# A change to a kernel

A Trainium2 kernel in raw Bass. Each change is traced through the code before it is run; then its result is given, and at the end why.

## The inputs

From the reference program:

~~~python
D_MODEL = 1024
BATCH = 1
SEQ = 2048
DEPTH = 2
CHUNK = 64
HEAD_DIM = 64
RMS_EPS = 1e-6
ATTN_SCALE = HEAD_DIM ** -0.5
A_HEADS = 4
A_V_DIM = 2 * HEAD_DIM
A_QK = A_HEADS * 2 * HEAD_DIM
A_WIDTH = A_HEADS * A_V_DIM
A_Q_BLOCK = 128
B_HEADS = 8
B_KV_HEADS = 2
B_GROUP = B_HEADS // B_KV_HEADS
B_WIDTH = B_HEADS * HEAD_DIM
B_KV = B_KV_HEADS * HEAD_DIM
WINDOW = 128
WINDOW_CHUNKS = WINDOW // CHUNK
T5_BUCKETS = 32
T5_MAX_DIST = 128
C_HEADS = 16
C_WIDTH = C_HEADS * HEAD_DIM
C_LEFT_CHUNKS = 8
C_BAND = (C_LEFT_CHUNKS + 1) * CHUNK
C_REL_CLIP = 128
EVEN_SIZES = (A_QK, A_QK, A_WIDTH, A_WIDTH, B_WIDTH, B_KV, B_KV, B_WIDTH)
EVEN_IN = 2 * A_QK + 2 * A_WIDTH + 2 * B_WIDTH + 2 * B_KV
EVEN_OUT = A_WIDTH + B_WIDTH
ODD_IN = 4 * C_WIDTH
N_EVEN = (DEPTH + 1) // 2
N_ODD = DEPTH // 2
kernel_name = 'chunk_causal_hybrid_diffattn_swa_chunkattn'
_drawn_inputs = setup_inputs
def setup_inputs(seed: int = 0) -> dict:
    key = jax.random.key(seed)
    ks = jax.random.split(key, 12)
    def nrm(k, shape, scale):
        return jax.random.normal(k, shape, jnp.float32) * scale
    return {
        'x': nrm(ks[0], (BATCH, SEQ, D_MODEL), 1.0),
        'norm_g': 1.0 + nrm(ks[1], (DEPTH, D_MODEL), 0.02),
        'final_g': 1.0 + nrm(ks[2], (D_MODEL,), 0.02),
        't5_table': nrm(ks[3], (T5_BUCKETS, A_HEADS + B_HEADS), 0.2),
        'w_in_even': nrm(ks[4], (N_EVEN, D_MODEL, EVEN_IN), D_MODEL ** -0.5),
        'w_out_even': nrm(ks[5], (N_EVEN, EVEN_OUT, D_MODEL), EVEN_OUT ** -0.5),
        'lam_params': nrm(ks[6], (N_EVEN, 4, HEAD_DIM), 0.1),
        'subln_g': 1.0 + nrm(ks[7], (N_EVEN, A_V_DIM), 0.02),
        'sinks': nrm(ks[8], (N_EVEN, B_HEADS), 0.5),
        'w_in_odd': nrm(ks[9], (N_ODD, D_MODEL, ODD_IN), D_MODEL ** -0.5),
        'w_out_odd': nrm(ks[10], (N_ODD, C_WIDTH, D_MODEL), C_WIDTH ** -0.5),
        'c_rel_bias': nrm(ks[11], (N_ODD, C_HEADS, 2 * C_REL_CLIP + 1), 0.2),
    }
def setup_inputs(seed=0):
    import zlib
    import numpy as np
    out = dict(_drawn_inputs(seed))
    spreads = {}
    factors = {'norm_g': 4.019, 'final_g': 7.758, 'subln_g': 8.0, 'sinks': 64.0, 'c_rel_bias': 7.612}
    for name, (base, spread) in spreads.items():
        noise = np.random.default_rng([zlib.crc32(name.encode()), seed]).standard_normal(out[name].shape)
        drawn = base * np.exp(spread * noise) if base else spread * noise
        out[name] = jnp.asarray(drawn.astype(out[name].dtype))
    for name, factor in factors.items():
        out[name] = (out[name] * factor).astype(out[name].dtype)
    return out
~~~

## The kernel

This version passes the check below. Parts that the changes do not touch are left out, as marked.

~~~python
from contextlib import ExitStack
import concourse.bass as bass
from concourse import mybir
F32 = mybir.dt.float32
F32R = mybir.dt.float32r
ALU = mybir.AluOpType
ACT = mybir.ActivationFunctionType
AX = mybir.AxisListType
P = 128
SEQ, D = 2048, 1024
KC = D // P
TILES = SEQ // P
BLK = 512
NBLK = SEQ // BLK
TPB = BLK // P
HD = 64
EPS = 1e-6
SCALE = HD ** -0.5
A_HEADS, B_HEADS, B_GROUP, C_HEADS = 4, 8, 4, 16
BUCKETS, MAX_DIST = 32, 128
CLIP = 128
LAM_INIT = 0.2
MASKED = 1.0e30
# ... lines 24 to 29 stand in the diff
    half = BUCKETS // 2
# ... lines 31 to 51 left out
class Stage:
    def __init__(self, nc, ctx, name, before=None):
        self.nc, self.ctx, self.name, self.before = nc, ctx, name, before
        self.semaphores = []
    def clear_before(self, eng):
        for sem in self.before.semaphores if self.before else []:
            eng.sem_clear(sem)
    def sb(self, name, shape, dt=F32):
        return self.ctx.enter_context(self.nc.sbuf_tensor(f"{self.name}_{name}", shape, dt))
    def ps(self, name, shape):
        return self.ctx.enter_context(self.nc.psum_tensor(f"{self.name}_{name}", shape, F32))
    def sem(self, name):
        self.semaphores.append(self.ctx.enter_context(self.nc.semaphore(f"{self.name}_{name}")))
# ... lines 65 to 71 stand in the diff
        h_lo = st.sb("h_lo", [P, KC, SEQ], F32R)
        w_raw = st.sb("w_raw", [P, KC * WMAX])
        w_hi = st.sb("w_hi", [P, 2, KC * WMAX], F32R)
        w_lo = st.sb("w_lo", [P, 2, KC * WMAX], F32R)
        hi_out = st.sb("hi_out", [P, 2, BLK], F32R)
        lo_out = st.sb("lo_out", [P, 2, BLK], F32R)
        f_out = st.sb("f_out", [P, 2, BLK])
# ... lines 79 to 82 left out
        turned = [st.ps(f"turned{i}", [P, KC, P]) for i in range(2)]
# ... lines 84 to 87 left out
        norm = g_dram is not None
# ... lines 89 to 92 left out
        stored_a, stored_b = st.sems("stored_a", 2), st.sems("stored_b", 2)
        held_pool = st.sem("held_pool")
        if norm:
# ... lines 96 to 101 left out
            at += 2 * BUCKETS
# ... lines 103 to 110 stand in the diff
        for factor, turns, col, col_step, row, row_step, n in qk:
            groups.append((turns, [(("qk", factor), [(col + j * SLAB, col_step, min(SLAB, n * P - j * SLAB))],
                                    (row + j * SLAB, row_step)) for j in range((n + 1) // 2)]))
        for turns, col, col_step, row, row_step, n in gates:
# ... lines 115 to 175 left out
        def _(pool):
            st.clear_before(pool)
            def constants():
                nc.gpsimd.memset(keep["ident"][:, :], 0.0).then_inc(ident_set, 1)
# ... lines 180 to 189 stand in the diff
                    pool.wait_ge(w_lo_done, s + ds_ * turn)
# ... lines 191 to 209 left out
        def _(sp):
            def load_tables():
# ... lines 212 to 217 left out
                sp.dma_start(lam_sb, src["lam_params"].partition_broadcast(P)[:, 0]).then_inc(tables_loaded, 16)
                sp.dma_start(keep["sink"][:, :], src["sinks"].partition_broadcast(P)[:, 0]).then_inc(tables_loaded, 16)
            def store_rows():
# ... lines 221 to 228 stand in the diff
                    b, c = divmod(k, chunks)
                    rows = bass.ds(row + c * P + row_step * turn, P)
                    sp.wait_ge(act_done, v + 1 + du_ * turn)
                    sp.dma_start(qh[rows, b * BLK:(b + 1) * BLK], hi_out[:, buf, :].bitcast(F32)).then_inc(stored_a[buf], 16)
                    sp.wait_ge(dve_done, v + 1 + du_ * turn)
                    sp.dma_start(ql[rows, b * BLK:(b + 1) * BLK], lo_out[:, buf, :].bitcast(F32)).then_inc(stored_b[buf], 16)
                elif kind == "gate":
                    b, c = divmod(k, 2)
                    rows = bass.ds(row + c * P + row_step * turn, P)
                    sp.wait_ge(dve_done, v + 1 + du_ * turn)
                    for part, sem in enumerate((stored_a[buf], stored_b[buf])):
# ... lines 240 to 250 stand in the diff
                sp.dma_start(x_buf[t % 3], x_v[t]).then_inc(x_loaded[t % 3], 16)
                if norm and t == 0:
                    sp.dma_start(g_sb[:, :], g_dram.partition_broadcast(P)).then_inc(g_loaded, 16)
# ... lines 254 to 259 left out
            def body(slab, s, ds_, u, du_, turn, before):
                if s > 0:
                    for k in range(units_of(slab)):
# ... lines 263 to 273 stand in the diff
            n = KC * sum(p[2] for p in first[1])
# ... lines 275 to 331 left out
                chained(nc.vector.tensor_scalar(keep["sink"][:, :], keep["sink"][:, :], -1.0, None, ALU.mult))
                nc.vector.tensor_scalar(keep["sub_g"][:, :], sub_g, 1.0 - LAM_INIT, None, ALU.mult)
                dve.wait_ge(exps_set, 1)
                chained(nc.vector.tensor_tensor(keep["nlam"][:, :], edots[:, 1:2], edots[:, 0:1], ALU.subtract))
                chained(nc.vector.tensor_scalar(keep["nlam"][:, :], keep["nlam"][:, :], -LAM_INIT, None, ALU.add))
# ... lines 337 to 370 left out
        def _(pe):
# ... lines 372 to 379 left out
                    last = nc.tensor.transpose(turned[t % 2][:, c, :], x_buf[t % 3][:, c * P:(c + 1) * P], keep["ident"][:, :])
                last.then_inc(turned_done, 1)
            def body(slab, s, ds_, u, du_, turn, before):
                kind, parts, _ = slab
                n = sum(p[2] for p in parts)
                half = s % 2
                for k in range(units_of(slab)):
# ... lines 387 to 393 stand in the diff
                        pe.wait_ge(h_lo_done, (k // 2 + 1) * TPB)
# ... lines 395 to 399 left out
                    for c in range(KC):
                        if s == 0 and c % (KC // 2) == 1 and TPB + 2 * k < TILES:
                            transposes(TPB + 2 * k + c // (KC // 2))
                        for wt, ht in ((w_hi, h_hi), (w_hi, h_lo), (w_lo, h_hi)):
# ... lines 404 to 407 left out
                            else:
                                b, cc = divmod(k, n // P)
                                last = nc.tensor.matmul(acc[v % 4][:, :], wt[:, half, c * n + cc * P:c * n + (cc + 1) * P],
                                                        ht[:, c, b * BLK:(b + 1) * BLK], **flags)
# ... lines 412 to 420 stand in the diff
        k_sb = [[st.sb(f"k{b}{m}", [P, SEQ], F32R) for m in range(2)] for b in range(2)]
        q_sb = [[[st.sb(f"q{b}{m}{s}", [P, SEQ], F32R) for s in range(2)] for m in range(2)] for b in range(2)]
        v_sb = st.sb("v", [P, 2, TILES, P])
# ... lines 424 to 430 stand in the diff
        part_max = st.sb("part_max", [P, 2, 4])
# ... lines 432 to 437 left out
        logits = [st.ps(f"logits{i}", [P, BLK]) for i in range(RING)]
# ... lines 439 to 445 stand in the diff
            st.sem(x) for x in ("mean_done", "root_done", "norm_done", "norm_turned", "norm_out", "stored"))
        LOADS = 13
        steps = [(h, i) for h in range(A_HEADS) for i in range(TILES)]
        parts = {}
        part = 0
# ... lines 451 to 460 left out
        group = 0
        for g, (h, i) in enumerate(steps):
            turns[g] = []
            for at in range(0, i + 1, TPB):
                turns[g].append((group, at, min(TPB, i + 1 - at)))
# ... lines 466 to 474 stand in the diff
                    sp.wait_ge(pv_done, TILES * (h - 1))
# ... lines 476 to 490 stand in the diff
            sp.wait_ge(stored, 16 * A_HEADS)
        @block.gpsimd
# ... lines 493 to 500 stand in the diff
            def qk(g, m, k):
# ... lines 502 to 522 left out
                    last = nc.tensor.transpose(turned[n % 2][:, t * P:(t + 1) * P], prob[g % 2][0][:, (at + t) * P:(at + t + 1) * P], keep["ident"][:, :])
                last.then_inc(turned_done, 1)
            def pv(g, k):
# ... lines 526 to 532 left out
                for t in range(at, at + tiles):
# ... lines 534 to 543 stand in the diff
                for k in range(NBLK if g >= 2 else 0):
# ... lines 545 to 554 left out
                    last = nc.tensor.transpose(turned[n % 2][:, t * P:(t + 1) * P], out[:, n * TPB + t, :], keep["ident"][:, :])
                last.then_inc(norm_turned, 1)
        @block.vector
        def _(dve):
# ... lines 559 to 582 left out
            def difference(g):
# ... lines 584 to 588 left out
                link(nc.vector.scalar_tensor_tensor(out=ratio[:, :], in0=row_sum[:, 0:1], scalar=keep["nlam"][:, 0:1],
                                                    in1=inv_sum[:, g % 4, 1:2], op0=ALU.mult, op1=ALU.mult))
                for n, at, tiles in turns[g]:
                    cols = slice(at * P, (at + tiles) * P)
                    nc.vector.scalar_tensor_tensor(out=prob[g % 2][0][:, cols], in0=prob[g % 2][1][:, cols], scalar=ratio[:, 0:1],
                                                   in1=prob[g % 2][0][:, cols], op0=ALU.mult, op1=ALU.add).then_inc(diff_done, 1)
# ... lines 595 to 603 stand in the diff
                    maxima(g, 0)
# ... lines 605 to 618 left out
        def _(act):
# ... lines 620 to 636 left out
            def squares(g):
                act.wait_ge(out_done, g + 1)
# ... lines 639 to 644 stand in the diff
                if 1 <= g <= G:
# ... lines 646 to 652 left out
            for n in range(A_HEADS * NBLK):
                h, b = divmod(n, NBLK)
                act.wait_ge(norm_turned, n + 1)
# ... lines 656 to 662 stand in the diff
        q_sb = [st.sb(f"q{b}", [P, SEQ], F32R) for b in range(2)]
        v_sb = st.sb("v", [P, 2, TILES, HD])
# ... lines 665 to 673 stand in the diff
        o_out = st.sb("o_out", [P, 2, BLK])
# ... lines 675 to 677 left out
        turned = st.ps("turned", [P, 2, BLK])
        turned_far = st.ps("turned_far", [P, BLK])
        o_ps = st.ps("o", [P, BLK])
# ... lines 681 to 688 stand in the diff
        stored = st.sems("stored", 2)
        W_PART = D // (heads // 2)
# ... lines 691 to 703 stand in the diff
            return width(k) > MAIN
        def full(k):
            return min(width(k), MAIN)
        mains = [0]
        for s in range(PAIRS):
            mains.append(mains[-1] + (1 if full(2 * s) == full(2 * s + 1) else 2))
        def main_leaves(eng, copy, s):
            eng.wait_ge(pair_turned, s + 1)
# ... lines 712 to 716 left out
            else:
                for half in range(2):
# ... lines 719 to 758 stand in the diff
        def _(pool):
            st.clear_before(pool)
            masks = [0]
            def mask(ins):
# ... lines 763 to 782 stand in the diff
                    pool.wait_ge(w_lo_done, n)
                pool.dma_start(w_raw[:, :, :], w_v[:, :, cols]).then_inc(w_loaded, 16)
                pool.wait_ge(w_loaded, 16 + 16 * n)
                nc.gpsimd.tensor_copy(w_hi[:, :, cols], w_raw[:, :, :]).then_inc(w_hi_done, 1)
# ... lines 787 to 802 stand in the diff
                cuts = [(END - w * P, BLK, i - w + 1)] if w > 2 else []
# ... lines 804 to 809 left out
                last.then_inc(qk_done, 1)
            def transposes(s):
                if s >= 1:
                    pe.wait_ge(main_copied, mains[s])
                    if back >= MAIN:
                        pe.wait_ge(far_copied, s)
                for half in range(2):
                    j = 2 * s + half
                    pe.wait_ge(exp_done, j + 1)
                    for t in range(full(j)):
                        last = nc.tensor.transpose(turned[:, half, t * P:(t + 1) * P], prob[:, j % 4, t * P:(t + 1) * P], keep["ident"][:, :])
                    if long(j):
                        last = nc.tensor.transpose(turned_far[:, half * P:(half + 1) * P], prob[:, j % 4, MAIN * P:WIDE], keep["ident"][:, :])
                last.then_inc(pair_turned, 1)
            def pv(s):
                pe.wait_ge(main_copied, mains[s + 1])
                if back >= MAIN:
                    pe.wait_ge(far_copied, s + 1)
                if s % GROUP == 0 and s >= GROUP:
# ... lines 829 to 834 stand in the diff
                        if t < w:
                            last = nc.tensor.matmul(o_ps[half * HD:(half + 1) * HD, at:at + P],
# ... lines 837 to 848 stand in the diff
                if s < PAIRS:
# ... lines 850 to 853 left out
                if s >= 2:
# ... lines 855 to 871 stand in the diff
                dve.wait_ge(qk_done, k + 1)
# ... lines 873 to 878 left out
                nc.vector.tensor_tensor_reduce(out=to, in0=s, in1=bias[:, b, WIDE - w * P:WIDE + SPARE], scale=1.0, scalar=HIGHEST,
                                               op0=ALU.add, op1=ALU.min, accum_out=neg_max[:, j:j + 1]).then_inc(max_done, 1)
            def far_leaves(s):
                dve.wait_ge(pair_turned, s + 1)
                if s >= 2:
                    dve.wait_ge(pv_done, s - 1)
                at = 0 if long(2 * s) else 1
                j = 2 * s % 4 + at
                nc.vector.tensor_copy(prob_t[:, j:2 * s % 4 + 2, MAIN * P:WIDE],
                                      turned_far[:, at * P:2 * P].rearrange("p (a c) -> p a c", c=P)).then_inc(far_copied, 1)
            for s in range(PAIRS + 1):
                if s < PAIRS:
                    maximum(2 * s)
                    maximum(2 * s + 1)
                if s >= 1:
                    if sinks:
                        main_leaves(dve, nc.vector.tensor_copy, s - 1)
                    else:
                        far_leaves(s - 1)
        @block.scalar
        def _(act):
# ... lines 900 to 908 left out
            def output_leaves(n):
                act.wait_ge(pv_done, (n + 1) * GROUP)
# ... lines 911 to 916 stand in the diff
# ... lines 917 to 924 left out
        st = Stage(nc, ctx, name, before)
# ... lines 926 to 946 left out
        ot = scr["ot"].rearrange("(c p) t -> p c t", p=P)
        gt = scr["gt"].rearrange("(c p) t -> p c t", p=P)
# ... lines 949 to 1059 left out
                    last = nc.tensor.transpose(spread[:, c, :], wide[:, t % 2, 2 * c:2 * c + 2, :], keep["ident"][:, :])
# ... lines 1061 to 1078 left out
A_W = A_HEADS * 2 * HD
BK_COL = 5 * A_W
B_KV = B_HEADS // B_GROUP * HD
BV_COL = BK_COL + B_KV
BG_COL = BV_COL + B_KV
C_W = C_HEADS * HD
# ... lines 1085 to 1095 stand in the diff
            return [mid.enter_context(nc.sbuf_tensor(f"{name}_{part}", [P, KC, D], F32R)) for part in ("hi", "lo")]
        stage = project(nc, None, "p0", keep, x, norm_g[0], src["w_in_even"][0], w_loaded[0],
# ... lines 1098 to 1122 stand in the diff
         "subln_g", "sinks", "w_in_odd", "w_out_odd", "c_rel_bias")
# ... lines 1124 to 1129 left out
    src = {name: nc.dram_tensor(f"in_{name}", arrays[f"in_{name}"].shape, F32, kind="ExternalInput").ap() for name in NAMES}
# ... lines 1131 to 1134 left out
~~~

## The check

Each version is built for the chip and then run in the instruction-level simulator with its race detector on. The run must end, and the outputs must be finite and agree with the reference within bounds. A version can fail by a data race, a semaphore race, a deadlock, NaN or inf, wrong values, a read of memory that it has not written, or a refusal by the build. The simulator fills memory that was never written with NaN and refuses most reads of bytes that still belong to an earlier tile.

## Change 1, to the kernel above

~~~diff
--- before.py
+++ after.py
@@ -24,6 +24,7 @@
 HIGHEST = 3.0e38
 NEAR = 2 * P
 REL = 383
+ROW = 384
 SLAB = 256
 WMAX = 320
 def t5_runs():
@@ -65,7 +66,7 @@
         return self.semaphores[-1]
     def sems(self, name, n):
         return [self.sem(f"{name}{i}") for i in range(n)]
-def project(nc, before, name, keep, x_dram, g_dram, w_dram, w_loaded, qk, gates, v_cols, qh, ql, gt, v_dram, src=None, scr=None):
+def project(nc, before, name, keep, x_dram, g_dram, w_dram, w_loaded, qk, gates, v_cols, scr, src=None):
     with ExitStack() as ctx:
         st = Stage(nc, ctx, name, before)
         h_hi = st.sb("h_hi", [P, KC, SEQ], F32R)
@@ -103,8 +104,10 @@
             tab_c = tables[0:C_HEADS, at:at + 2 * CLIP + 1]
             at += 2 * CLIP + 8
             row_a, row_b, row_c = (tables[0:n, at + r * (REL + 1):at + r * (REL + 1) + REL] for r, n in enumerate((A_HEADS, B_HEADS, C_HEADS)))
-            tables_loaded, rows_stored = st.sem("tables_loaded"), st.sem("rows_stored")
+            tables_loaded, rows_stored, rows_spread = st.sem("tables_loaded"), st.sem("rows_stored"), st.sem("rows_spread")
             ident_set, rows_set, chain, dots_set, exps_set = (st.sem(x) for x in ("ident_set", "rows_set", "chain", "dots_set", "exps_set"))
+        qh, ql, gt = scr["qh"], scr["ql"], scr["gt"]
+        by_head = {name: scr[name].rearrange("h p t d -> t p h d") for name in ("v0_b", "v1")}
         w_v = w_dram.rearrange("(c p) n -> p c n", p=P)
         x_v = x_dram.rearrange("(t p) d -> t p d", p=P)
         groups = []
@@ -180,10 +183,6 @@
                 pool.wait_ge(ident_set, 1)
                 nc.gpsimd.affine_select(out=keep["ident"][:, :], in_=keep["ident"][:, :], compare_op=ALU.not_equal,
                                         fill=1.0, base=0, pattern=[[-1, P]], channel_multiplier=1).then_inc(ident_set, 1)
-                nc.gpsimd.memset(keep["flip"][:, :], 0.0).then_inc(ident_set, 1)
-                pool.wait_ge(ident_set, 3)
-                nc.gpsimd.affine_select(out=keep["flip"][:, :], in_=keep["flip"][:, :], compare_op=ALU.not_equal,
-                                        fill=1.0, base=1 - P, pattern=[[1, P]], channel_multiplier=1).then_inc(ident_set, 1)
             def body(slab, s, ds_, u, du_, turn, before):
                 n = sum(p[2] for p in slab[1])
                 if s >= 1:
@@ -221,8 +220,16 @@
                 sp.wait_ge(rows_set, 3)
                 for r, row in enumerate((row_a, row_b, row_c)):
                     sp.dma_start(scr[("row_a", "row_b", "row_c")[r]], row).then_inc(rows_stored, 16)
+            def spread_row(r):
+                sp.wait_ge(rows_stored, 48)
+                one = scr[("row_a", "row_b", "row_c")[r]][0:1, 0:1]
+                heads = (A_HEADS, B_HEADS, C_HEADS)[r]
+                rows = bass.AP(tensor=one.tensor, offset=one.offset, ap=[[REL, heads], [0, P], [1, REL]])
+                sp.dma_start(scr[("skew_a", "skew_b", "skew_c")[r]][:, :, 0:REL], rows).then_inc(rows_spread, 16)
             def store(slab, v, du_, k, turn):
-                kind, parts, (row, row_step) = slab
+                kind, parts, out = slab
+                if kind != "v":
+                    row, row_step = out
                 buf = v % 2
                 if kind[0] == "qk":
                     chunks = parts[0][2] // P
@@ -240,11 +247,15 @@
                         at = part * BLK // 2
                         sp.dma_start(gt[rows, b * BLK + at:b * BLK + at + BLK // 2], f_out[:, buf, at:at + BLK // 2]).then_inc(sem, 16)
                 else:
-                    n = sum(p[2] for p in parts) // 2
+                    at = 0
                     sp.wait_ge(dve_done, v + 1 + du_ * turn)
-                    for part, sem in enumerate((stored_a[buf], stored_b[buf])):
-                        sp.dma_start(v_dram[k * P:(k + 1) * P, bass.ds(row + part * n + row_step * turn, n)],
-                                     f_out[:, buf, part * n:(part + 1) * n]).then_inc(sem, 16)
+                    for (dest, first, step, n), sem in zip(out, (stored_a[buf], stored_b[buf])):
+                        if n % HD == 0 and dest in by_head:
+                            heads = bass.ds(first // HD + step // HD * turn, n // HD)
+                            sp.dma_start(by_head[dest][k][:, heads, :], f_out[:, buf, at:at + n].rearrange("p (h d) -> p h d", d=HD)).then_inc(sem, 16)
+                        else:
+                            sp.dma_start(scr[dest][k * P:(k + 1) * P, bass.ds(first + step * turn, n)], f_out[:, buf, at:at + n]).then_inc(sem, 16)
+                        at += n
             for t in range(TILES):
                 if t >= 3:
                     sp.wait_ge(turned_done, t - 2)
@@ -263,11 +274,13 @@
                         store(slab, u + k, du_, k, turn)
                 if norm and s == 1:
                     store_rows()
+                if norm and 2 <= s <= 4:
+                    spread_row(s - 2)
             each_slab(sp, body)
             for sem in stored_a + stored_b:
                 sp.wait_ge(sem, 16 * (total_units // 2))
             if norm:
-                sp.wait_ge(rows_stored, 48)
+                sp.wait_ge(rows_spread, 48)
         @block.scalar
         def _(act):
             first = groups[0][1][0]
@@ -387,7 +400,7 @@
                     v = u + k
                     if v == 0 and s == 0:
                         if norm:
-                            pe.wait_ge(ident_set, 4)
+                            pe.wait_ge(ident_set, 2)
                         for t in range(TPB):
                             transposes(t)
                     if s == 0 and k % 2 == 0:
@@ -412,9 +425,9 @@
                     last.then_inc(mm_done, 1)
             each_slab(pe, body)
         return st
-def toeplitz(row_dram, heads):
-    one = row_dram[0:1, 0:1]
-    return bass.AP(tensor=one.tensor, offset=one.offset, ap=[[1, P], [REL, heads], [1, NEAR]])
+def skewed(rows, first, heads):
+    one = rows[first:first + 1, 0:1, P - 1:P]
+    return bass.AP(tensor=one.tensor, offset=one.offset, ap=[[ROW - 1, P], [P * ROW, heads], [1, NEAR]])
 def diff_attn(nc, before, keep, scr):
     with ExitStack() as ctx:
         st = Stage(nc, ctx, "a", before)
@@ -424,7 +437,6 @@
         bias = st.sb("bias", [P, A_HEADS, BLK])
         prob = [[st.sb(f"prob{b}{m}", [P, SEQ]) for m in range(2)] for b in range(2)]
         prob_t = st.sb("prob_t", [P, 2, SEQ])
-        bias_raw = prob[1][1][:, 0:A_HEADS * NEAR].rearrange("p (h j) -> p h j", h=A_HEADS)
         out = st.sb("out", [P, A_HEADS * TILES, P])
         square = st.sb("square", [P, P])
         ssq, mean, root, inv = (st.sb(x, [P, A_HEADS * TILES]) for x in ("ssq", "mean", "root", "inv"))
@@ -439,7 +451,7 @@
         turned = [st.ps(f"turned{i}", [P, BLK]) for i in range(2)]
         o_ps = st.ps("o", [P, P])
         head_loaded = [st.sems(f"head_loaded{b}_", NBLK) for b in range(2)]
-        bias_loaded, flipped, bias_made, mask_set, chain = (st.sem(x) for x in ("bias_loaded", "flipped", "bias_made", "mask_set", "chain"))
+        bias_loaded, mask_set, chain = (st.sem(x) for x in ("bias_loaded", "mask_set", "chain"))
         qk_done, max_done, exp_done, diff_done, turned_done, prob_t_done, pv_done, out_done, sq_done = (
             st.sem(x) for x in ("qk_done", "max_done", "exp_done", "diff_done", "turned_done", "prob_t_done", "pv_done", "out_done", "sq_done"))
         mean_done, root_done, norm_done, norm_turned, norm_out, stored = (
@@ -466,9 +478,17 @@
                 group += 1
         G = len(steps)
         block = ctx.enter_context(nc.Block())
+        def load_map(eng, h, m, n):
+            cols = slice(n * BLK, (n + 1) * BLK)
+            b, loaded = h % 2, head_loaded[h % 2][n]
+            q_at = (2 * h + m) * HD
+            k_at = A_W + q_at
+            for part_, at, other in ((scr["qh"], 0, HD), (scr["ql"], HD, 0)):
+                eng.dma_start(k_sb[b][m][at:at + HD, cols].bitcast(F32), part_[k_at:k_at + HD, cols]).then_inc(loaded, 16)
+                eng.dma_start(q_sb[b][m][0][at:at + HD, cols].bitcast(F32), part_[q_at:q_at + HD, cols]).then_inc(loaded, 16)
+                eng.dma_start(q_sb[b][m][1][other:other + HD, cols].bitcast(F32), part_[q_at:q_at + HD, cols]).then_inc(loaded, 16)
         @block.sync
         def _(sp):
-            sp.dma_start(bias_raw, toeplitz(scr["row_a"], A_HEADS)).then_inc(bias_loaded, 16)
             for h in range(A_HEADS):
                 b = h % 2
                 if h >= 2:
@@ -476,15 +496,12 @@
                 for n in range(NBLK):
                     cols = slice(n * BLK, (n + 1) * BLK)
                     loaded = head_loaded[b][n]
-                    for m in range(2):
-                        q_at = (2 * h + m) * HD
-                        k_at = A_W + q_at
-                        for part_, at, other in ((scr["qh"], 0, HD), (scr["ql"], HD, 0)):
-                            sp.dma_start(k_sb[b][m][at:at + HD, cols].bitcast(F32), part_[k_at:k_at + HD, cols]).then_inc(loaded, 16)
-                            sp.dma_start(q_sb[b][m][0][at:at + HD, cols].bitcast(F32), part_[q_at:q_at + HD, cols]).then_inc(loaded, 16)
-                            sp.dma_start(q_sb[b][m][1][other:other + HD, cols].bitcast(F32), part_[q_at:q_at + HD, cols]).then_inc(loaded, 16)
+                    load_map(sp, h, 0, n)
+                    if h == 0 and n == 0:
+                        continue
+                    load_map(sp, h, 1, n)
                     sp.dma_start(v_sb[:, b, n * TPB:(n + 1) * TPB, :],
-                                 scr["v0"][cols, h * P:(h + 1) * P].rearrange("(t p) c -> p t c", p=P)).then_inc(loaded, 16)
+                                 scr["v0_a"][cols, h * P:(h + 1) * P].rearrange("(t p) c -> p t c", p=P)).then_inc(loaded, 16)
             for h in range(A_HEADS):
                 sp.wait_ge(norm_out, NBLK * (h + 1))
                 sp.dma_start(scr["ot"][h * P:(h + 1) * P, :], prob[h // 2][h % 2][:, :]).then_inc(stored, 16)
@@ -493,8 +510,7 @@
         def _(pool):
             st.clear_before(pool)
             nc.gpsimd.memset(bias[:, :, 0:BLK - NEAR], 0.0).then_inc(mask_set, 1)
-            pool.wait_ge(mask_set, 1)
-            pool.wait_ge(bias_made, A_HEADS // 2)
+            pool.wait_ge(bias_loaded, 16)
             nc.gpsimd.memset(bias[0:HD, :, BLK - HD:BLK], MASKED).then_inc(mask_set, 1)
         @block.tensor
         def _(pe):
@@ -534,10 +550,6 @@
                     last = nc.tensor.matmul(o_ps[:, :], prob_t[:, g % 2, t * P:(t + 1) * P], v_sb[:, h % 2, t, :], start=t == 0, stop=t == i)
                 if k == len(turns[g]) - 1:
                     last.then_inc(pv_done, 1)
-            pe.wait_ge(bias_loaded, 16)
-            for n in range(A_HEADS // 2):
-                nc.tensor.matmul(turned[n % 2][:, :], keep["flip"][:, :], bias_raw[:, 2 * n:2 * n + 2, :], start=True, stop=True).then_inc(flipped, 1)
-            pe.wait_ge(bias_made, A_HEADS // 2)
             for g in range(G + 2):
                 for k in range(NBLK if g < G else 0):
                     qk(g, 0, k)
@@ -595,9 +607,6 @@
             def output(g):
                 dve.wait_ge(pv_done, g + 1)
                 nc.vector.tensor_scalar(out[:, g, :], o_ps[:, :], inv_sum[:, g % 4, 0:1], None, ALU.mult).then_inc(out_done, 1)
-            for n in range(A_HEADS // 2):
-                dve.wait_ge(flipped, n + 1)
-                nc.vector.tensor_copy(bias[:, 2 * n:2 * n + 2, BLK - NEAR:BLK], turned[n % 2][:, :].rearrange("p (h j) -> p h j", h=2)).then_inc(bias_made, 1)
             dve.wait_ge(mask_set, 2)
             for g in range(G + 2):
                 if g < G:
@@ -639,6 +648,9 @@
                 if g >= 1:
                     act.wait_ge(sq_done, g)
                 nc.scalar.activation(square[:, :], out[:, g, :], ACT.Square, accum_out=ssq[:, g:g + 1]).then_inc(sq_done, 1)
+            act.dma_start(bias[:, :, BLK - NEAR:BLK], skewed(scr["skew_a"], 0, A_HEADS)).then_inc(bias_loaded, 16)
+            load_map(act, 0, 1, 0)
+            act.dma_start(v_sb[:, 0, 0:TPB, :], scr["v0_a"][0:BLK, 0:P].rearrange("(t p) c -> p t c", p=P)).then_inc(head_loaded[0][0], 16)
             for g in range(G + 3):
                 if g < G:
                     exponentials(g, 0)
@@ -656,7 +668,7 @@
                 nc.scalar.activation(prob[h // 2][h % 2][:, b * BLK:(b + 1) * BLK], turned[n % 2][:, :], ACT.Copy,
                                      scale=keep["sub_g"][:, 0:1]).then_inc(norm_out, 1)
         return st
-def band_attn(nc, before, name, keep, scr, heads, back, q_row, k_row, group, v_dram, bias_row, o_row, sinks, w_dram, w_loaded, w_hi, w_lo, sums):
+def band_attn(nc, before, name, keep, scr, heads, back, q_row, k_row, group, v_dram, skew, o_row, sinks, w_dram, w_loaded, w_hi, w_lo, sums):
     with ExitStack() as ctx:
         st = Stage(nc, ctx, name, before)
         k_sb = [[st.sb(f"k{b}{s}", [P, SEQ], F32R) for s in range(2)] for b in range(2)]
@@ -665,9 +677,8 @@
         WIDE = (back + 1) * P
         SPARE = 1 if sinks else 0
         MAIN = 4
-        bias_all = st.sb("bias_all", [P, heads, NEAR + SPARE])
-        bias_raw = st.sb("bias_raw", [P, heads, NEAR])
-        bias = st.sb("bias", [P, 2, WIDE + SPARE])
+        BIASES = heads if sinks else 2
+        bias = st.sb("bias", [P, BIASES, WIDE + SPARE])
         shifted = st.sb("shifted", [P, 2, WIDE + SPARE]) if sinks else None
         prob = st.sb("prob", [P, 4, WIDE + SPARE])
         prob_t = st.sb("prob_t", [P, 4, WIDE])
@@ -681,8 +692,11 @@
         HALVES = 2
         HALF = SEQ // HALVES
         head_loaded = [st.sems(f"head_loaded{b}_", HALVES) for b in range(2)]
-        bias_loaded, flipped, bias_made, bias_masked, bias_set = (
-            st.sem(x) for x in ("bias_loaded", "flipped", "bias_made", "bias_masked", "bias_set"))
+        FIRST = ((0, NEAR), (NEAR, 3 * NEAR), (3 * NEAR, SEQ))
+        first_loaded = st.sems("first_loaded", len(FIRST))
+        v_loaded = [st.sems(f"v_loaded{b}_", HALVES) for b in range(2)]
+        bias_loaded = st.sems("bias_loaded", 2)
+        bias_masked, bias_set = (st.sem(x) for x in ("bias_masked", "bias_set"))
         qk_done, max_done, exp_done, zero_set, pv_done, o_done = (
             st.sem(x) for x in ("qk_done", "max_done", "exp_done", "zero_set", "pv_done", "o_done"))
         pair_turned, main_copied, far_copied = (st.sem(x) for x in ("pair_turned", "main_copied", "far_copied"))
@@ -691,13 +705,14 @@
         w_raw = st.sb("w_raw", [P, KC, W_PART])
         w_hi_done, w_lo_done = (st.sem(x) for x in ("w_hi_done", "w_lo_done"))
         w_v = w_dram.rearrange("(c p) n -> p c n", p=P)
-        LOADS = 7
-        MASKS = 4 if sinks else 3
+        LOADS = 6
         G = heads * TILES
         PAIRS = G // 2
         GROUP = 4
         def tile_of(k):
-            return k % TILES // 2 + k % 2 * (TILES // 2)
+            return k % TILES
+        def loads(h):
+            return h // group // 2 + 1 if group == 1 else h // group + 1
         def width(k):
             return min(tile_of(k), back) + 1
         def long(k):
@@ -719,40 +734,54 @@
                     n = full(j + half) * P
                     copy(prob_t[:, j % 4 + half, 0:n], turned[:, half, 0:n]).then_inc(main_copied, 1)
         block = ctx.enter_context(nc.Block())
+        def first_piece(eng, n, name):
+            lo, hi = FIRST[n]
+            at, other = (0, HD) if name == "qh" else (HD, 0)
+            keys, cols = scr[name][k_row:k_row + HD, lo:hi], slice(lo, hi)
+            eng.dma_start(q_sb[0][at:at + HD, cols].bitcast(F32), scr[name][q_row:q_row + HD, cols]).then_inc(first_loaded[n], 16)
+            eng.dma_start(k_sb[0][0][at:at + HD, cols].bitcast(F32), keys).then_inc(first_loaded[n], 16)
+            eng.dma_start(k_sb[0][1][other:other + HD, cols].bitcast(F32), keys).then_inc(first_loaded[n], 16)
+            if name == "ql":
+                tiles = slice(lo // P, hi // P)
+                eng.dma_start(v_sb[:, 0, tiles, :], v_dram[0][:, tiles, :]).then_inc(first_loaded[n], 16)
+        def load_qk(eng, h, n):
+            b, cols, loaded = h % 2, slice(n * HALF, (n + 1) * HALF), head_loaded[h % 2][n]
+            q_at, k_at = q_row + h * HD, k_row + h // group * HD
+            for part, at, other in ((scr["qh"], 0, HD), (scr["ql"], HD, 0)):
+                eng.dma_start(q_sb[b][at:at + HD, cols].bitcast(F32), part[q_at:q_at + HD, cols]).then_inc(loaded, 16)
+                if h % group < 2:
+                    eng.dma_start(k_sb[b][0][at:at + HD, cols].bitcast(F32), part[k_at:k_at + HD, cols]).then_inc(loaded, 16)
+                    eng.dma_start(k_sb[b][1][other:other + HD, cols].bitcast(F32), part[k_at:k_at + HD, cols]).then_inc(loaded, 16)
+            if h % group >= 2:
+                eng.sem_inc(loaded, 16 * (LOADS - 2))
+        def load_v(eng, h, n):
+            tiles = slice(n * HALF // P, (n + 1) * HALF // P)
+            eng.dma_start(v_sb[:, h % 2, tiles, :], v_dram[h // group][:, tiles, :]).then_inc(v_loaded[h % 2][n], 16)
         @block.sync
         def _(sp):
-            sp.dma_start(bias_raw[:, :, :], toeplitz(scr[bias_row], heads)).then_inc(bias_loaded, 16)
-            def load(h):
-                b = h % 2
-                q_at, k_at, v_at = q_row + h * HD, k_row + h // group * HD, h // group * HD
-                for n in range(HALVES):
-                    cols = slice(n * HALF, (n + 1) * HALF)
-                    loaded = head_loaded[b][n]
-                    keys = h % group < 2
-                    for part, at, other in ((scr["qh"], 0, HD), (scr["ql"], HD, 0)):
-                        sp.dma_start(q_sb[b][at:at + HD, cols].bitcast(F32), part[q_at:q_at + HD, cols]).then_inc(loaded, 16)
-                        if keys:
-                            sp.dma_start(k_sb[b][0][at:at + HD, cols].bitcast(F32), part[k_at:k_at + HD, cols]).then_inc(loaded, 16)
-                            sp.dma_start(k_sb[b][1][other:other + HD, cols].bitcast(F32), part[k_at:k_at + HD, cols]).then_inc(loaded, 16)
-                    if keys:
-                        sp.dma_start(v_sb[:, b, n * HALF // P:(n + 1) * HALF // P, :],
-                                     v_dram[cols, v_at:v_at + HD].rearrange("(t p) c -> p t c", p=P)).then_inc(loaded, 16)
-                    else:
-                        sp.sem_inc(loaded, 16 * 5)
-            def store(h):
+            for n, (lo, hi) in enumerate(FIRST):
+                first_piece(sp, n, "qh")
+            for n in range(HALVES):
+                load_qk(sp, 1, n)
+                load_v(sp, 1, n)
+            def store(h, r):
                 rows = slice(o_row + h * HD, o_row + (h + 1) * HD)
-                for r in range(2):
-                    n = 2 * h + r
-                    sp.wait_ge(o_done, n + 1)
-                    for half in range(2):
-                        at = half * HALF + r * BLK
-                        sp.dma_start(scr["ot"][rows, at:at + BLK], o_out[half * HD:(half + 1) * HD, n % 2, :]).then_inc(stored[n % 2], 16)
-            load(0)
-            load(1)
+                n = 2 * h + r
+                sp.wait_ge(o_done, n + 1)
+                to = scr["ot"][rows, r * HALF:(r + 1) * HALF].rearrange("d (u x c) -> x d u c", x=2, c=P)
+                for half in range(2):
+                    sp.dma_start(to[half], o_out[half * HD:(half + 1) * HD, n % 2, :].rearrange("d (u c) -> d u c", c=P)).then_inc(stored[n % 2], 16)
             for h in range(heads):
-                store(h)
+                store(h, 0)
                 if h + 2 < heads:
-                    load(h + 2)
+                    sp.wait_ge(qk_done, TILES * (h + 1))
+                    for n in range(HALVES):
+                        load_qk(sp, h + 2, n)
+                store(h, 1)
+                if h + 2 < heads and (h + 2) % group < 2:
+                    sp.wait_ge(pv_done, TILES // 2 * (h + 1))
+                    for n in range(HALVES):
+                        load_v(sp, h + 2, n)
             for b in range(2):
                 sp.wait_ge(stored[b], 32 * heads)
         @block.gpsimd
@@ -763,20 +792,29 @@
                 masks[0] += 1
                 ins.then_inc(bias_masked, 1)
                 pool.wait_ge(bias_masked, masks[0])
-            if back > 1:
+            def load_bias(h):
+                if h >= 2:
+                    pool.wait_ge(max_done, TILES * (h - 1))
+                pool.dma_start(bias[:, h % 2, WIDE - NEAR:WIDE], skewed(skew, h, 1)[:, 0, :]).then_inc(bias_loaded[h % 2], 16)
+            def finish_bias(h):
+                pool.wait_ge(bias_loaded[h % 2], 16 * (h // 2 + 1))
+                nc.gpsimd.memset(bias[0:HD, h % 2, WIDE - HD:WIDE], MASKED).then_inc(bias_set, 1)
+                pool.wait_ge(bias_set, h + 1)
+            if sinks:
+                pool.dma_start(bias[:, :, 0:NEAR], skewed(skew, 0, heads)).then_inc(bias_loaded[0], 16)
+                mask(nc.gpsimd.tensor_copy(bias[:, :, NEAR], keep["sink"][:, :]))
+                pool.wait_ge(bias_loaded[0], 16)
+                mask(nc.gpsimd.memset(bias[0:HD, :, NEAR - HD:NEAR], MASKED))
+                mask(nc.gpsimd.memset(bias[0:HD, :, 0:HD], MASKED))
+                nc.gpsimd.memset(bias[HD:P, :, 0:P], MASKED).then_inc(bias_set, 1)
+                pool.wait_ge(bias_set, 1)
+            else:
+                load_bias(0)
+                load_bias(1)
                 mask(nc.gpsimd.memset(bias[:, :, 0:WIDE - NEAR], 0.0))
                 mask(nc.gpsimd.memset(bias[HD:P, :, 0:HD], MASKED))
-            pool.wait_ge(bias_made, heads // 2)
-            mask(nc.gpsimd.memset(bias_all[0:HD, :, NEAR - HD:NEAR], MASKED))
-            if back == 1:
-                mask(nc.gpsimd.memset(bias_all[0:HD, :, 0:HD], MASKED))
-                mask(nc.gpsimd.memset(bias_all[HD:P, :, 0:P], MASKED))
-            if sinks:
-                mask(nc.gpsimd.tensor_copy(bias_all[:, :, NEAR], keep["sink"][:, :]))
-            def pick(h):
-                if h >= 2:
-                    pool.wait_ge(max_done, TILES * (h - 1))
-                nc.gpsimd.tensor_copy(bias[:, h % 2, WIDE - NEAR:WIDE + SPARE], bias_all[:, h, :]).then_inc(bias_set, 1)
+                finish_bias(0)
+                finish_bias(1)
             def weights(n):
                 cols = slice(n * W_PART, (n + 1) * W_PART)
                 if n >= 1:
@@ -787,16 +825,23 @@
                 pool.wait_ge(w_hi_done, 1 + n)
                 nc.gpsimd.tensor_tensor(w_lo[:, :, cols], w_raw[:, :, :], w_hi[:, :, cols].bitcast(F32), ALU.subtract).then_inc(w_lo_done, 1)
             for n in range(heads // 2):
-                pick(2 * n)
-                pick(2 * n + 1)
+                if n >= 1 and not sinks:
+                    load_bias(2 * n)
+                    finish_bias(2 * n)
+                    load_bias(2 * n + 1)
+                    finish_bias(2 * n + 1)
                 weights(n)
             pool.wait_ge(w_lo_done, heads // 2)
         @block.tensor
         def _(pe):
             def qk(k):
                 b, i, w = k // TILES % 2, tile_of(k), width(k)
-                if k % TILES < HALVES:
-                    pe.wait_ge(head_loaded[b][k % TILES], 16 * LOADS * (k // TILES // 2 + 1))
+                for n, (lo, hi) in enumerate(FIRST if k < TILES else ()):
+                    if i == lo // P:
+                        pe.wait_ge(first_loaded[n], 16 * (LOADS + 1))
+                if k >= TILES and i % (TILES // HALVES) == 0:
+                    h = k // TILES
+                    pe.wait_ge(head_loaded[b][i // (TILES // HALVES)], 16 * LOADS * (h // 2 + (1 if b else 0)))
                 if k >= 2:
                     pe.wait_ge(max_done if sinks else exp_done, k - 1)
                 s_ps = logits[k % 2]
@@ -829,6 +874,9 @@
                     pe.wait_ge(o_done, s // GROUP)
                 at = s % GROUP * P
                 j = 2 * s
+                h, i = divmod(j, TILES)
+                if h >= 1 and h % group < 2 and i % (TILES // HALVES) == 0:
+                    pe.wait_ge(v_loaded[h % 2][i // (TILES // HALVES)], 16 * (loads(h) - (0 if h % 2 else 1)))
                 for t in range(max(width(j), width(j + 1))):
                     for half in range(2):
                         w = width(j + half)
@@ -837,12 +885,6 @@
                                                     v_sb[:, j // TILES % 2, tile_of(j + half) - w + 1 + t, :],
                                                     prob_t[:, (j + half) % 4, t * P:(t + 1) * P], start=t == 0, stop=t == w - 1)
                 last.then_inc(pv_done, 1)
-            pe.wait_ge(bias_loaded, 16)
-            for n in range(heads // 2):
-                if n >= 2:
-                    pe.wait_ge(bias_made, n - 1)
-                nc.tensor.matmul(turned[:, n % 2, :], keep["flip"][:, :], bias_raw[:, 2 * n:2 * n + 2, :], start=True, stop=True).then_inc(flipped, 1)
-            pe.wait_ge(bias_made, heads // 2)
             if sinks:
                 pe.wait_ge(zero_set, len(logits))
             for s in range(PAIRS + 2):
@@ -855,17 +897,13 @@
                     pv(s - 2)
         @block.vector
         def _(dve):
-            for n in range(heads // 2):
-                dve.wait_ge(flipped, n + 1)
-                nc.vector.tensor_copy(bias_all[:, 2 * n:2 * n + 2, 0:NEAR], turned[:, n % 2, :].rearrange("p (h j) -> p h j", h=2)).then_inc(bias_made, 1)
             if sinks:
                 for s_ps in logits:
                     nc.vector.memset(s_ps[:, END:END + 1], 0.0).then_inc(zero_set, 1)
                 dve.wait_ge(zero_set, 2)
-            dve.wait_ge(bias_masked, MASKS)
             def maximum(k):
-                b, i, w, j = k // TILES % 2, k % TILES, width(k), k % 4
-                if i == 0:
+                b, i, w, j = k // TILES % BIASES, k % TILES, width(k), k % 4
+                if i == 0 and (k == 0 or not sinks):
                     dve.wait_ge(bias_set, k // TILES + 1)
                 if k >= 4:
                     dve.wait_ge(exp_done, k - 3)
@@ -911,6 +949,8 @@
                 if n >= 2:
                     act.wait_ge(stored[n % 2], 32 * (n // 2))
                 nc.scalar.activation(o_out[:, n % 2, :], o_ps[:, :], ACT.Copy).then_inc(o_done, 1)
+            for n in range(len(FIRST)):
+                first_piece(act, n, "ql")
             for s in range(PAIRS + 2):
                 if s < PAIRS:
                     exponential(2 * s)
@@ -1085,11 +1125,12 @@
 def trunk(nc, src, out):
     scr = {name: nc.dram_tensor(f"scr_{name}", shape, dt, kind="Internal").ap() for name, shape, dt in (
         ("qh", (2 * C_W, SEQ), F32), ("ql", (2 * C_W, SEQ), F32), ("gt", (D, SEQ), F32), ("ot", (D, SEQ), F32),
-        ("v0", (SEQ, A_W + B_KV), F32), ("v1", (SEQ, C_W), F32), ("x1", (SEQ, D), F32), ("xn", (SEQ, D), F32),
-        ("row_a", (A_HEADS, REL), F32), ("row_b", (B_HEADS, REL), F32), ("row_c", (C_HEADS, REL), F32))}
+        ("v0_a", (SEQ, A_W), F32), ("v0_b", (B_KV // HD, P, TILES, HD), F32), ("v1", (C_HEADS, P, TILES, HD), F32), ("x1", (SEQ, D), F32), ("xn", (SEQ, D), F32),
+        ("row_a", (A_HEADS, REL), F32), ("row_b", (B_HEADS, REL), F32), ("row_c", (C_HEADS, REL), F32),
+        ("skew_a", (A_HEADS, P, ROW), F32), ("skew_b", (B_HEADS, P, ROW), F32), ("skew_c", (C_HEADS, P, ROW), F32))}
     with ExitStack() as ctx:
         keep = {name: ctx.enter_context(nc.sbuf_tensor(f"keep_{name}", shape, F32)) for name, shape in (
-            ("ident", [P, P]), ("flip", [P, P]), ("sink", [P, B_HEADS]), ("sub_g", [P, 1]), ("nlam", [P, 1]))}
+            ("ident", [P, P]), ("sink", [P, B_HEADS]), ("sub_g", [P, 1]), ("nlam", [P, 1]))}
         w_loaded = [ctx.enter_context(nc.semaphore(f"w_loaded{i}")) for i in range(4)]
         x, norm_g = src["x"][0], src["norm_g"]
         def out_weights(name):
@@ -1098,25 +1139,28 @@
                         qk=[(-SCALE, 1, 0, 0, 0, 0, 4), (1.0, 1, A_W, 0, A_W, 0, 4), (-SCALE, 1, 4 * A_W, 0, 2 * A_W, 0, 4),
                             (1.0, 1, BK_COL, 0, 3 * A_W, 0, 1)],
                         gates=[(2, 3 * A_W, BG_COL - 3 * A_W, 0, A_W, 4)],
-                        v_cols=[(1, [([(2 * A_W, 0, WMAX)], (0, 0)),
-                                     ([(2 * A_W + WMAX, 0, A_W - WMAX), (BV_COL, 0, B_KV)], (WMAX, 0))])],
-                        qh=scr["qh"], ql=scr["ql"], gt=scr["gt"], v_dram=scr["v0"], src=src, scr=scr)
+                        v_cols=[(1, [([(2 * A_W, 0, WMAX)], (("v0_a", 0, 0, WMAX // 2), ("v0_a", WMAX // 2, 0, WMAX // 2))),
+                                     ([(2 * A_W + WMAX, 0, A_W - WMAX), (BV_COL, 0, B_KV)],
+                                      (("v0_a", WMAX, 0, A_W - WMAX), ("v0_b", 0, 0, B_KV)))])],
+                        scr=scr, src=src)
         stage = diff_attn(nc, stage, keep, scr)
         with ExitStack() as mid:
             w_hi, w_lo = out_weights("w_out0")
             sums = mid.enter_context(nc.sbuf_tensor("sums0", [P, B_HEADS, TILES], F32))
-            stage = band_attn(nc, stage, "b", keep, scr, B_HEADS, 1, 2 * A_W, 3 * A_W, B_GROUP, scr["v0"][:, A_W:], "row_b", A_W, True,
+            stage = band_attn(nc, stage, "b", keep, scr, B_HEADS, 1, 2 * A_W, 3 * A_W, B_GROUP, scr["v0_b"], scr["skew_b"], A_W, True,
                               src["w_out_even"][0], w_loaded[1], w_hi, w_lo, sums)
             stage = output(nc, stage, "o0", keep, scr, x, w_hi, w_lo, scr["x1"], scr["xn"], norm_g[1], sums, B_HEADS)
         stage = project(nc, stage, "p1", keep, scr["xn"], None, src["w_in_odd"][0], w_loaded[2],
                         qk=[(-SCALE, 1, 0, 0, 0, 0, 4), (-SCALE, 1, 2 * SLAB, 0, 2 * SLAB, 0, 4), (1.0, 2, C_W, 2 * SLAB, C_W, 2 * SLAB, 4)],
                         gates=[(2, 3 * C_W, 2 * SLAB, 0, 2 * SLAB, 4)],
-                        v_cols=[(2, [([(2 * C_W, 2 * SLAB, SLAB)], (0, 2 * SLAB)), ([(2 * C_W + SLAB, 2 * SLAB, SLAB)], (SLAB, 2 * SLAB))])],
-                        qh=scr["qh"], ql=scr["ql"], gt=scr["gt"], v_dram=scr["v1"])
+                        v_cols=[(2, [([(2 * C_W + j * SLAB, 2 * SLAB, SLAB)], (("v1", j * SLAB, 2 * SLAB, SLAB // 2),
+                                                                                ("v1", j * SLAB + SLAB // 2, 2 * SLAB, SLAB // 2)))
+                                     for j in range(2)])],
+                        scr=scr)
         with ExitStack() as mid:
             w_hi, w_lo = out_weights("w_out1")
             sums = mid.enter_context(nc.sbuf_tensor("sums1", [P, C_HEADS, TILES], F32))
-            stage = band_attn(nc, stage, "c", keep, scr, C_HEADS, 4, 0, C_W, 1, scr["v1"], "row_c", 0, False,
+            stage = band_attn(nc, stage, "c", keep, scr, C_HEADS, 4, 0, C_W, 1, scr["v1"], scr["skew_c"], 0, False,
                               src["w_out_odd"][0], w_loaded[3], w_hi, w_lo, sums)
             stage = output(nc, stage, "o1", keep, scr, scr["x1"], w_hi, w_lo, None, out, src["final_g"], sums, C_HEADS)
 NAMES = ("x", "norm_g", "final_g", "t5_table", "w_in_even", "w_out_even", "lam_params",
~~~

### Trace

1. Hunks in the diff's order.
- Constant ROW=384. `project` now takes `scr`. It gains semaphore `rows_spread` and `by_head` views of `v0_b` and `v1`.
- `keep["flip"]` goes. `ident_set` now ends at 2, and PE waits 2.
- `spread_row` copies row_a/b/c into skew_a/b/c. `v` stores take a list of destinations.
- `toeplitz` becomes `skewed`.
- `diff_attn`: `bias_raw`, `flipped`, `bias_made` and the flip matmuls go. The bias DMA and part of head 0's loads move to ScalarE's queue. Pool waits `bias_loaded`.
- `band_attn`: `bias_all`/`bias_raw` go, and `bias` has BIASES heads. New `first_loaded`, `v_loaded`, `bias_loaded[2]`; LOADS 7→6. `tile_of(k)` becomes `k % TILES`, and the store is rearranged. Pool builds the bias. PE and DVE lose the flip blocks.
- `trunk`: new DRAM shapes and arguments.

2. Skew indices. `skewed` starts at column 127 of row 0 and steps ROW-1=383 per partition, so partition p, column j reads row p, column 127-p+j. For p=0 that is 127..382, for p=127 it is 0..255. `spread_row` writes `[:, :, 0:REL]`, columns 0..382. Column 383 is never read. The removed flip gave partition p the values row[(127-p)+j], which agrees.

3. Order of the spread. Each `spread_row` begins with `sp.wait_ge(rows_stored, 48)`, the full count of three DMAs, issued at s=1. The slabs s=2,3,4 lie among the seven qk slabs with turns 1, so each is issued once. The end waits `rows_spread` 48, which completes the writes before the stage ends.

4. `ident_set`: memset adds 1, affine_select adds 1, and the new PE wait is 2. The printed code keeps no use of `flip`.

5. V stores. p0 slab 0: 160+160=320 columns of `f_out`. Slab 1: 192 to `v0_a` at 320 and 128 to `v0_b`, heads 0..1. Each unit still raises one `stored_a` and one `stored_b`. p1: first//64 is 0, 2, 4, 6, plus 8*turn, two heads each, so the last is 14..15 of 16. The destination dims p, h, d match `f_out` viewed as p, h, d, and the partition stays in dim 0 on the SBUF side.

6. `diff_attn` counts. For h=0, n=0, SP issues 6 and ScalarE issues 6+1, total 13=LOADS. The `continue` skips exactly what ScalarE issues. For `bias`, the Pool memset covers columns 0:256 and the DMA 256:512; the masked memset follows `bias_loaded` 16. `mask_set` reaches 2 only when both memsets end, and DVE waits 2, so the dropped wait of 1 leaves no gap.

7. `band_attn` first loads. FIRST spans tiles 0-1, 2-5, 6-15. Per piece "qh" issues 3 and "ql" 4; PE waits 16*7 at i=0, 2, 6. Every key tile up to i is covered, and V arrives under the same count. Later heads: two q and four k DMAs equal 6; where keys are skipped, `sem_inc` supplies 64. The head wait is 96 for h=1 and 96 for h=2 (slot 0 had no head-0 load), which agrees.

8. V waits. group=1: h=1 waits 16, h=2 waits 16*(2-1), h=3 waits 32. group=4: h=1 16, h=4 16*(2-1), h=5 32. Reuse of slots is guarded by `qk_done` TILES*(h+1) and `pv_done` 8*(h+1). Could SP's order deadlock? `store(h,0)` needs only head h's first four pairs, and the next loads come behind work already supplied. No cycle appears.

9. Bias on Pool. Stage b: 8×257 with SPARE column 256 from the sink, masks, then `bias_set` 1 after self-waits. Stage c: two slots of 640, with `load_bias(h)` waiting `max_done` TILES*(h-1), and `bias_set` h+1 matching DVE's `k // TILES + 1`. The order is closed by `pool.wait_ge(bias_set, h + 1)`.

10. Output order. Pair s now holds tiles 2s and 2s+1; `o_ps` column block is s%4, half is the partition half. The store's `d (u x c) -> x d u c` puts half x and block u at tile 8r+2u+x. This agrees.

11. What else depends on `tile_of`? The old order paired tiles i and i+8, so the second of every pair was at least 8. The new order pairs (0,1), (2,3), (4,5)... Stage c has back=4, and `long(k)` holds where width exceeds MAIN=4, that is from tile 4. So the pairs (0,1) and (2,3) have no long member.
- mains: full widths (1,2) and (3,4) take two copies, later pairs one; `mains` counts this alike for all users.
- `transposes(0)`: `if long(j)` is false for both halves, so `turned_far` receives nothing.
- `far_leaves(0)` on DVE is called without condition in stage c: `far_leaves(s - 1)`. It computes `at = 0 if long(2 * s) else 1`, hence at=1, j=1, and copies `turned_far[:, P:2P]` into `prob_t[:, 1:2, 512:640]`.

12. Does something write `turned_far` first? The removed flip matmuls wrote `turned`, not `turned_far`. The printed DVE memsets touch `logits` and only under `sinks`. The only printed writer is `transposes` under `long(j)`, first true at s=2. Before the change, pair 0 was tiles 0 and 8: long(8) was true and at=1 matched. Now s=0 and s=1 read bytes of a PSUM tensor that this stage never wrote. Left-out lines could in principle hold a memset, but none is printed.

13. Is the copied block used? `pv` takes t only below w, and w is 1 and 2 for s=0, 3 and 4 for s=1, so block 4 is not consumed. The result would not be harmed by the bytes; the read itself is the fault. On the chip the bank holds whatever an earlier kernel or stage left, as the Trainium skill's PSUM page says that nothing resets its data. In the simulator these are unwritten bytes or an earlier tensor's.

14. Correction sought for later heads: h=1, s=8 reads `turned_far` left by head 0, already written and ordered by `pair_turned`, so only head 0 offends. PE's wait on `far_copied` still counts one per pair, so no deadlock follows.

15. Weighing. Bias, loads, semaphores and stores close. The certain oddity is `far_leaves(0)` in stage c, met on every schedule before any wrong value could appear. The forecast is a refused read of PSUM that holds no data of this tensor. The chance of a pass rests on the copied block being unused and the read being tolerated.

Verdict before the run: it reads memory that it has not written, or goes out of bounds (chance of passing: 17 in 100).

### Result

The version read memory that it had not written, or went out of bounds.

~~~text
RuntimeError: Attempt to read data for psum tensor c_turned_far (id: 35) accessed memory that's potentially conflicting with
  - p1_acc2 (line 63, 
~~~

## Trying a fix

Steps 11 and 12 found it: `c_turned_far` is the source of `far_leaves(0)`, whose pair has no long tile; `p1_acc2`, an accumulator of stage p1, last held those bytes. The message is cut after "line 63". The copy must happen, and be counted, only for long pairs.

~~~diff
--- before.py
+++ after.py
@@ -723,4 +723,7 @@
         for s in range(PAIRS):
             mains.append(mains[-1] + (1 if full(2 * s) == full(2 * s + 1) else 2))
+        fars = [0]
+        for s in range(PAIRS):
+            fars.append(fars[-1] + (1 if long(2 * s + 1) else 0))
         def main_leaves(eng, copy, s):
             eng.wait_ge(pair_turned, s + 1)
@@ -857,6 +860,6 @@
                 if s >= 1:
                     pe.wait_ge(main_copied, mains[s])
-                    if back >= MAIN:
-                        pe.wait_ge(far_copied, s)
+                    if fars[s]:
+                        pe.wait_ge(far_copied, fars[s])
                 for half in range(2):
                     j = 2 * s + half
@@ -869,6 +872,6 @@
             def pv(s):
                 pe.wait_ge(main_copied, mains[s + 1])
-                if back >= MAIN:
-                    pe.wait_ge(far_copied, s + 1)
+                if fars[s + 1]:
+                    pe.wait_ge(far_copied, fars[s + 1])
                 if s % GROUP == 0 and s >= GROUP:
                     pe.wait_ge(o_done, s // GROUP)
@@ -921,4 +924,6 @@
                 if s >= 2:
                     dve.wait_ge(pv_done, s - 1)
+                if not long(2 * s + 1):
+                    return
                 at = 0 if long(2 * s) else 1
                 j = 2 * s % 4 + at
~~~

Pairs (0,1) and (2,3) of every head now skip the copy, and `fars` lowers PE's counts to six per head. DVE keeps its waits on `pair_turned` and `pv_done`, so any ordering drawn from them stays. `pv` reads block 4 only for long tiles. The risks are a left-out wait on `far_copied` and a second fault that the early stop in stage c hid; neither shows in the printed lines. Chance of passing: 83 in 100.

The patched version passed the check.

The passing run confirms the diagnosis and both recounted waits together; neither wait was tested alone, and the patched version was not run on a chip. The patch cures the fault for the check. "only for long pairs" overstates the need: as step 14 found, only head 0's first two pairs offended. The patch gives up nothing that change 1 set out to do. `at` is now always 0, a leftover rather than a fault.

## Why change 1 failed

The rule that decides the case comes from the stated check: most reads of memory not written, or of bytes that still belong to an earlier tile, are refused, this `tensor_copy`'s among them, whether or not the value read is used later.

Before the change, the second tile of each pair was at least 8, and so always long in stage c. PE therefore wrote the second half of `turned_far` in every pair, and `at = 1` kept DVE to that half when the first tile was short. That pairing alone protected the unconditional call.

By the code, a chip should not be harmed: for those pairs `pv` uses blocks below w, at most 4 of them, so the copied block 4 goes unused, and PE's waits on `far_copied` keep it off `turned_far` during the copy (not run).

On a chip. Only the checker objects to this; by the code and the pages no harm to the result on a chip follows (not run).

The trace in hindsight. The forecast was right, by the true cause. Steps 11 and 12 decided it: one re-evaluated the pairs under the new `tile_of`, the other looked for a writer of `turned_far`. Step 14 rightly confined the offence to head 0. Recounted and agreeing: the first-load waits of 16*7, the head waits of 96, the V waits of 16 and 32, and the skew columns 127..382 and 0..255. The result settles step 12's doubt about a memset in left-out lines, and step 15's whether the read would be tolerated. Step 3's single issue of each `spread_row` rests on the left-out `each_slab`; the patched version keeps those lines unchanged and passes. The `mask` helper that step 9 uses is printed in the diff's context, and its self-waits are as stated.

To carry over. When a change renumbers which tiles share a pair, re-evaluate every conditional write and the unconditional copy that reads its buffer, from the first pair on; if the copy is then made conditional, recount the waits that assume one copy per pair.
